# A change to a kernel

A Trainium2 kernel in raw Bass. Each change is traced through the code before it is run; then its result is given, and at the end why.

## The inputs

From the reference program:

~~~python
D_MODEL = 1024
BATCH = 1
SEQ = 1024
DEPTH = 1
D_SSM = D_MODEL // 2
SSM_GROUP = 16
N_SSM_GROUPS = D_SSM // SSM_GROUP
SSM_STATE = 64
HEAD_DIM = 64
D_ATTN = D_MODEL - D_SSM
N_HEADS = D_ATTN // HEAD_DIM
N_KV_HEADS = 2
GQA = N_HEADS // N_KV_HEADS
D_KV = N_KV_HEADS * HEAD_DIM
D_IN = D_SSM + D_ATTN + 6 * D_KV + 3 * N_HEADS
CMP_BLOCK = 32
CMP_STRIDE = 16
SEL_BLOCK = 64
SEL_TOPK = 16
N_LOCAL_BLOCKS = 2
WINDOW = 512
Q_BLOCK = 128
N_BUCKETS = 32
MAX_DISTANCE = 128
N_GROUPS = 4
EXPERTS_PER_GROUP = 8
TOPK_EXPERT = 2
D_EXPERT = D_MODEL // 4
EPS = 1e-6
NEG = -1e30
BIG = 1e9
kernel_name = 'hymba_s5_nsa_hier_moe_block'
~~~

The reference program's inputs, by name, type and shape:

~~~text
x: float32 [1, 1024, 1024]
norm1_g: float32 [1, 1024]
norm2_g: float32 [1, 1024]
final_g: float32 [1024]
w_in: float32 [1, 1024, 1816]
w_out: float32 [1, 1024, 1024]
ssm_a_re: float32 [1, 32, 64]
ssm_a_im: float32 [1, 32, 64]
ssm_b_re: float32 [1, 32, 64, 16]
ssm_b_im: float32 [1, 32, 64, 16]
ssm_c_re: float32 [1, 32, 16, 64]
ssm_c_im: float32 [1, 32, 16, 64]
ssm_d: float32 [1, 32, 16]
ssm_log_dt: float32 [1, 32]
ssm_w_glu: float32 [1, 512, 1024]
cmp_pos: float32 [1, 2, 32, 64]
cmp_w1: float32 [1, 2, 32, 64, 64]
cmp_w2: float32 [1, 2, 64, 64]
rel_bias: float32 [32, 8]
router_g_w: float32 [1, 1024, 4]
router_g_b: float32 [1, 4]
router_e_w: float32 [1, 4, 1024, 8]
router_e_b: float32 [1, 4, 8]
exp_w_gate: float32 [1, 4, 8, 1024, 256]
exp_w_up: float32 [1, 4, 8, 1024, 256]
exp_w_down: float32 [1, 4, 8, 256, 1024]
~~~

## The kernel

This version passes the check below. Parts that the changes do not touch are left out, as marked.

~~~python
from contextlib import ExitStack
import numpy as np
import concourse.bass as bass
from concourse import mybir
F32 = mybir.dt.float32
I32 = mybir.dt.int32
ALU = mybir.AluOpType
ACT = mybir.ActivationFunctionType
AX = mybir.AxisListType
P = 128
T = 1024
D = 1024
NT = T // P
KD = D // P
EPS = 1e-6
MASKED = -1e30
GROUPS, GH, STATE, STEPS = 32, 16, 64, 8
GL = GROUPS // 2
CHUNKS = T // STEPS
HEADS, KV, HD = 8, 2, 64
GQA = HEADS // KV
CMP_BLOCK, CMP_STRIDE, WINDOW = 32, 16, 512
NCMP = (T - CMP_BLOCK) // CMP_STRIDE + 1
BUCKETS, MAX_DIST = 32, 128
NEAR = 2 * P
# ... lines 26 to 29 left out
NEAR_W = NEAR + P
# ... lines 31 to 33 left out
BIAS_COLS = NEAR_W + CMP_STRIDE * CMP_Y
def bucket_of(dist):
    half = BUCKETS // 2
# ... lines 37 to 56 left out
    tables = np.concatenate([near, cmp_], 1)
# ... lines 58 to 75 left out
class Chain:
    def __init__(self, eng, sem, n=0):
        self.eng, self.sem, self.n = eng, sem, n
    def __call__(self, ins):
        self.n += 1
        ins.then_inc(self.sem, 1)
        self.eng.wait_ge(self.sem, self.n)
    def note(self, ins):
        self.n += 1
        ins.then_inc(self.sem, 1)
    def sync(self):
        self.eng.wait_ge(self.sem, self.n)
def bc(ap, n, at):
    dims = [list(d) for d in ap.ap]
    dims.insert(at, [0, n])
    return bass.AP(tensor=ap.tensor, offset=ap.offset, ap=dims)
def stage_project(nc, d, m, psum, sem, sb):
    w_view = d["w_in"][0].rearrange("(p k) n -> p k n", k=KD)
    x_view = d["x"][0].rearrange("(i p) n -> i p n", p=P)
# ... lines 95 to 107 stand in the diff
    s5 = {k: sb("s5_" + k, [P, n, GL]) for k, n in
          dict(a=2, dt=1, z=2, e=1, em=1, t=8, cs=2, lam=2, lm=2, den=1, w=2, pw=2 * (STEPS + 1)).items()}
    bri = sb("bri", [P, 2, GL, GH])
    cri = xbuf[:].rearrange("p a b -> p (a b)")[:, 3072:3584].rearrange("p (r g h) -> p r g h", r=2, g=GL)
    tmp = xbuf[:].rearrange("p a b -> p (a b)")[:, 0:GL * (STEPS + 1) * GH]
    tables, tabx = m["early"][0:BUCKETS + 1, 0:BIAS_COLS], m["early"][0:BUCKETS + 1, BIAS_COLS:BIAS_COLS + HEADS]
    rows = m["early"][0:HEADS, BIAS_COLS + HEADS:2 * BIAS_COLS + HEADS]
    fifth = -(-BIAS_COLS // 5)
    pieces = [(c0, min(fifth, BIAS_COLS - c0)) for c0 in range(0, BIAS_COLS, fifth)]
# ... lines 117 to 160 stand in the diff
                c0, w = loads[n]
                sp.wait_ge(mm_done, last_of_load[n - 2] + 1)
                sp.dma_start(wring[:, n % 2, :, 0:w], w_view[:, :, c0:c0 + w]).then_inc(w_loaded[n % 2], 16)
        @block.gpsimd
# ... lines 165 to 170 stand in the diff
                        gp.dma_start(craw[:, ri, t, gh * 64:gh * 64 + 64],
                                     d[name][0, gh * GL + t * 8:gh * GL + t * 8 + 8].rearrange("g h p -> (g h) p")
                                     ).then_inc(s5_in, 16)
            for ri, name in enumerate(("ssm_a_re", "ssm_a_im")):
                gp.dma_start(araw[:, ri].rearrange("l (h p) -> l h p", h=2),
                             d[name][0].rearrange("(h l) p -> l h p", h=2)).then_inc(s5_in, 16)
            for ri, name in enumerate(("ssm_b_re", "ssm_b_im")):
                for gh in range(2):
                    gp.dma_start(bri[gh * 64:gh * 64 + 64, ri],
                                 d[name][0, gh * GL:gh * GL + GL].rearrange("g p h -> p g h")).then_inc(s5_in, 16)
            for gh in range(2):
                src = d["ssm_log_dt"][0, gh * GL:gh * GL + GL]
                gp.dma_start(s5["dt"][gh * 64:gh * 64 + 64, 0], bc(src, 64, 0)).then_inc(s5_in, 16)
            gp.wait_ge(rows_out, 5)
            gp.dma_start(m["bias_rows"], rows).then_inc(rows_stored, 16)
# ... lines 186 to 279 stand in the diff
                    else:
# ... lines 281 to 309 stand in the diff
    mean, u = t[:, 0:w], t[:, w:2 * w]
    chain.note(V.tensor_scalar(mean, ss, 1.0 / D, EPS, ALU.mult, ALU.add))
    chain(V.reciprocal(out, root))
    chain(V.tensor_tensor(u, out, out, ALU.mult))
    chain(V.tensor_tensor(u, u, mean, ALU.mult))
    chain(V.tensor_scalar(u, u, -0.5, 1.5, ALU.mult, ALU.add))
    chain(V.tensor_tensor(out, out, u, ALU.mult))
def s5_parameters(nc, dve, chain, m, s5, bri, cri, tmp, psum, s5_in, raw_t, exp_in, exp_out):
    V = nc.vector
# ... lines 319 to 332 left out
    a, dt, z, e, em, t, cs, lam, lm, den, w = (s5[k] for k in "a dt z e em t cs lam lm den w".split())
    dve.wait_ge(s5_in, 16 * 16)
    dve.sem_inc(exp_in, 1)
    dve.wait_ge(raw_t, 1)
# ... lines 337 to 346 stand in the diff
    c1, c2 = 6.28125, float(np.float32(2 * np.pi - 6.28125))
    c3 = float(2 * np.pi - 6.28125 - c2)
    ts(t[:, 2], t[:, 6], -c1, None, ALU.mult)
    tt(t[:, 2], z[:, 1], t[:, 2], ALU.add)
# ... lines 351 to 360 stand in the diff
    ts(t[:, 0], t[:, 1], -1.0, 1.0, ALU.mult, ALU.add)
# ... lines 362 to 367 left out
    tt(t[:, 0], t[:, 0], em[:, 0], ALU.subtract)
# ... lines 369 to 379 stand in the diff
    chain(V.reciprocal(den[:, 0], den[:, 0]))
    ts(t[:, 1], a[:, 1], -1.0, None, ALU.mult)
# ... lines 382 to 389 stand in the diff
    ts(pw[:, :, 1], lam[:], 1.0, None, ALU.mult)
# ... lines 391 to 407 stand in the diff
        for k in range(STEPS + 1):
# ... lines 409 to 421 stand in the diff
    ts(cs[:, 0], cs[:, 0], 1.0, None, ALU.add)
    def square(z, x, y):
        chain.note(V.tensor_tensor(x, z[:, 0], z[:, 1], ALU.mult))
        tt(y, z[:, 1], z[:, 1], ALU.mult)
        tt(z[:, 0], z[:, 0], z[:, 0], ALU.mult)
        chain.note(V.tensor_tensor(z[:, 0], z[:, 0], y, ALU.subtract))
# ... lines 428 to 438 stand in the diff
        if n < CHUNKS:
            square(cs, t[:, 0], t[:, 1])
def stage_s5(nc, d, m, psum, sem, sb):
    V = nc.vector
    ut = m["ys"][:].rearrange("p a (b c) -> p (a b) c", c=CHUNKS)
    y_sb = m["u"][:].rearrange("p (i a) b -> p i (a b)", i=STEPS)
# ... lines 445 to 456 left out
    tmp = sb("s5b_tmp", [P, 1024])
    skip = sb("skip", [both, GL])
    diag = tmp[0:both, 0:GH]
    dmul = tmp[0:both, 512:512 + GL * GH].rearrange("p (g h) -> p g h", h=GH)
    t_done, t_out = sem("s5_t_done"), [sem("s5_t_out_act"), sem("s5_t_out_dve")]
# ... lines 462 to 465 left out
    taps_done, taps_out, taps_ready, m3_zero, m3_in = (sem(x) for x in ("taps_done", "taps_out", "taps_ready", "m3_zero", "m3_in"))
    skip_in, wglu_in = sem("skip_in"), sem("wglu_in")
    y_done, y_out, yt_done, yt_out = sem("y_done"), sem("y_out"), sem("yt_done"), sem("yt_out")
    glu_done, sig_done, glu_out = sem("glu_done"), sem("sig_done"), sem("glu_out")
    chain_s = sem("s5_chain")
    order = [("in", 0), ("in", 1), ("in", 2), ("scan", 0), ("in", 3), ("in", 4), ("scan", 1), ("back", 0), ("in", 5), ("in", 6),
             ("scan", 2), ("back", 1), ("in", 7), ("scan", 3), ("back", 2), ("back", 3)]
    def in_part(n):
        return tmp[:, (n % 2) * 512:(n % 2) * 512 + 512].rearrange("p (g r c) -> p g r c", g=2, r=2)
    def copy_transposed(eng, copy, n):
        eng.wait_ge(t_done, n + 1)
        dst = (ut[:, 4 * n:4 * n + 4] if n < 8 else
               m1[:, (n - 8) // 4, 4 * ((n - 8) % 4):4 * ((n - 8) % 4) + 4])
        copy(dst, psum[n % 4][:].rearrange("p (g c) -> p g c", g=4)).then_inc(t_out[n % 2], 1)
    with nc.Block() as block:
        @block.sync
        def _(sp):
# ... lines 483 to 494 left out
            for i in range(2):
                for odd in range(2):
                    src = d["cmp_w1"][0, i].rearrange("(l o) e f -> o e l f", o=2)[odd]
# ... lines 498 to 542 left out
        def _(pe):
# ... lines 544 to 548 left out
                    ins = nc.tensor.transpose(psum[n % 4][:, k * P:k * P + P], src, m["ident"])
# ... lines 550 to 608 left out
            for n in range(8):
                if n >= 2:
                    pe.wait_ge(glu_out, n - 1)
                for part in range(2):
                    for k in range(4):
                        c0 = part * 512 + (n // 2) * P
                        ins = nc.tensor.matmul(psum[(2 + n % 2, 4 + n % 2)[part]][:], wglu[:, k, c0:c0 + P],
                                               yt[:, k, (n % 2) * 512:(n % 2) * 512 + 512], start=k == 0, stop=k == 3)
                ins.then_inc(glu_done, 1)
        @block.vector
        def _(dve):
            chain = Chain(dve, chain_s)
            def tt(o, a, b, op):
                chain(V.tensor_tensor(o, a, b, op))
            chain.note(V.memset(bbz, 0.0))
            chain.sync()
            for gh in range(2):
                half = slice(gh * 64, gh * 64 + 64)
# ... lines 627 to 635 left out
            V.tensor_tensor(taps[:, :, 0:GH], taps[:, :, 0:GH], dmul, ALU.add).then_inc(taps_ready, 1)
# ... lines 637 to 652 left out
            def turned_back(n):
                g4 = slice(4 * n, 4 * n + 4)
                t = turned_im[:, n]
                if n == 0:
                    dve.wait_ge(m3_in, 16 * 2 * STEPS)
# ... lines 658 to 663 left out
            for kind, n in order:
                {"in": turned_in, "scan": scans, "back": turned_back}[kind](n)
            for n in range(8):
                dve.wait_ge(yt_done, n + 1)
                dst = yt[:, n // 2].rearrange("p (c i) -> p i c", i=STEPS)[:, 4 * (n % 2):4 * (n % 2) + 4]
                V.tensor_copy(dst, psum[n % 4][:].rearrange("p (i c) -> p i c", i=4)).then_inc(yt_out, 1)
            for n in range(8):
                dve.wait_ge(sig_done, n + 1)
                V.tensor_tensor(m["ys"][:, n // 2, (n % 2) * 512:(n % 2) * 512 + 512], psum[2 + n % 2][:],
                                tmp[:, (n % 2) * 512:(n % 2) * 512 + 512], ALU.mult).then_inc(glu_out, 1)
def stage_compress(nc, d, m, psum, sem, sb):
    V = nc.vector
    rows_d = m["bias_rows"]
    pt = sb("cmp_pt", [P, 2, GQA, P])
    ctm = sb("ctm", [P, HEADS, CMP_TM])
    w1, flipped = m["w1"], m["flipped"]
    win = m["wout"][:].rearrange("p a b -> p (a b)")[:, 0:4096].rearrange("p (i l v n) -> p i l v n", i=2, v=KV, n=NC)
    w2 = sb("w2", [HD, 2, HD])
    posraw = sb("posraw", [2 * CMP_BLOCK, 2, HD])
    hid_b = sb("hid_b", [HD, 2])
# ... lines 684 to 695 left out
    t_done, t_out, pv_done, o_out = sem("c_t_done"), sem("c_t_out"), sem("c_pv_done"), sem("c_o_out")
    scaled, near_zero = sem("c_scaled"), sem("near_zero")
    flip_done, flip_out = sem("flip_done"), sem("flip_out")
    chain_s, act_s = sem("cmp_chain"), sem("cmp_act_chain")
# ... lines 700 to 782 left out
                    ins = nc.tensor.matmul(psum[c % 4][:, h * P:h * P + P], m["qt"][:, h, c * P:c * P + P], kc[:],
                                           start=True, stop=True)
# ... lines 785 to 853 left out
    V = nc.vector
# ... lines 855 to 862 left out
    t_done, t_out, pv_done = sem("t_done2"), [sem("t_out_act"), sem("t_out_dve")], sem("pv_done")
    coef_done, wide_done = sem("coef_done"), sem("wide_done")
    o_out, o_ready = m["o_out"], m["o_ready"]
    chain_s = sem("att_chain")
# ... lines 867 to 872 left out
    parts = [[(v, j) for v in range(KV) for j in range(len(brs))] for _, _, brs in units]
# ... lines 874 to 879 left out
        c, _, brs = units[u]
# ... lines 881 to 969 left out
                        ins = nc.tensor.matmul(psum[2 * v + j][:, 0:k1 - k0], m["qt"][half, i, c * P:c * P + P],
                                               keys[half, k0:k1], start=True, stop=True)
# ... lines 972 to 986 left out
                        ins = nc.tensor.transpose(psum[4 + r % 2][:, n * P:n * P + P], src, m["ident"])
# ... lines 988 to 1081 left out
def stage_out(nc, d, m, psum, sem, sb):
    V = nc.vector
    xn = sb("xn2", [P, 2, D])
    h2t = sb("h2t", [P, 2, KD, P])
    junk = sb("junk", [P, D])
    ss = sb("ss2", [P, NT])
    root = sb("root2", [P, NT])
    rstd = sb("rstd2", [P, NT])
    newton = sb("newton2", [P, 2])
    o_done, x_done, ss_done, root_done = sem("o_done"), sem("x1_done"), sem("ss2_done"), sem("root2_done")
    xn_ready, stored = sem("xn2_ready"), m["xn_stored"]
    t_done, t_out, l_done, l_out = sem("t2_done"), sem("t2_out"), sem("l_done"), sem("l_out")
    chain_s = sem("out_chain")
    xn_rows = m["xn_rows"].rearrange("(i p) n -> i p n", p=P)
    with nc.Block() as block:
        @block.gpsimd
        def _(gp):
            add_branches(nc, gp, m, NT - 1)
        @block.sync
        def _(sp):
            for i in range(NT):
                sp.wait_ge(xn_ready, i + 1)
# ... lines 1104 to 1119 left out
        def _(pe):
# ... lines 1121 to 1129 left out
            def transposes(i):
                pe.wait_ge(x_done, 2 * i + 2)
                for half in range(2):
# ... lines 1133 to 1135 left out
                    for k in range(4):
                        src = m["x1"][:, i, :].rearrange("p (q k) -> p k q", k=KD)[:, 4 * half + k]
                        ins = nc.tensor.transpose(psum[4 + half][:, k * P:k * P + P], src, m["ident"])
# ... lines 1139 to 1151 left out
            for i in range(NT):
# ... lines 1153 to 1159 left out
                route(i)
        @block.vector
        def _(dve):
            chain = Chain(dve, chain_s)
            dve.wait_ge(m["x_in"], 16)
            dve.wait_ge(m["r_in"], 16 * 8)
            def residual(i, half):
                n = 2 * i + half
                dve.wait_ge(o_done, n + 1)
                dst = m["x1"][:, i, half * 512:half * 512 + 512]
                V.tensor_tensor(dst, dst, psum[n % 4], ALU.add).then_inc(x_done, 1)
            def normalise(i):
                inverse_root(nc, chain, rstd[:, i:i + 1], root[:, i:i + 1], ss[:, i:i + 1], newton)
                if i >= 2:
                    dve.wait_ge(stored[i % 2], 16 * (i // 2))
                V.tensor_scalar(xn[:, i % 2], m["x1"][:, i], rstd[:, i:i + 1], None, ALU.mult).then_inc(xn_ready, 1)
# ... lines 1176 to 1179 left out
            def transposed(i):
                if i >= 2:
                    dve.wait_ge(l_done, i - 1)
                for half in range(2):
                    dve.wait_ge(t_done, 2 * i + half + 1)
                    V.tensor_tensor(h2t[:, i % 2, 4 * half:4 * half + 4], psum[4 + half].rearrange("p (k q) -> p k q", k=4),
                                    bc(m["g2"][:, 4 * half:4 * half + 4], P, 2), ALU.mult).then_inc(t_out, 1)
# ... lines 1187 to 1189 left out
            for i in range(NT):
                if i + 1 < NT:
                    dve.wait_ge(root_done, i + 1)
                    normalise(i)
# ... lines 1194 to 1196 left out
                else:
                    transposed(i)
                    dve.wait_ge(root_done, i + 1)
                    normalise(i)
                logits(i)
            dve.wait_ge(l_out, NT)
def stage_route(nc, d, m, psum, sem, sb):
    V = nc.vector
    tiles = E + SLOT_TILES_EXTRA
    s1 = {n: sb("r_" + n, [P, NT]) for n in "gmax gsum l1 l2 x inv ms".split()}
# ... lines 1207 to 1225 left out
    ovid = sb("ovid", [P, 16])
# ... lines 1227 to 1233 stand in the diff
        @block.gpsimd
# ... lines 1235 to 1238 left out
        def _(sp):
            for b in range(2):
                load_gate_up(nc, d, m, sp, b, b)
            sp.dma_start(m["fg"][:], bc(d["final_g"], P, 0)).then_inc(fg_in, 16)
# ... lines 1243 to 1246 left out
        def _(act):
            act.wait_ge(exp_in, 1)
            nc.scalar.activation(gt[:], gt[:], ACT.Exp).then_inc(exp_out, 1)
            nc.scalar.activation(s1["x"][:], s1["x"][:], ACT.Exp).then_inc(exp_out, 1)
        @block.tensor
        def _(pe):
            pe.wait_ge(cum_ready, 1)
            flat = "p i e -> p (i e)"
            nc.tensor.matmul(psum[0][:, 0:NT * E], m["before"], sel[:].rearrange(flat), start=True, stop=False)
            nc.tensor.matmul(psum[0][:, 0:NT * E], m["ones"], cum[:, 0:NT].rearrange(flat), start=False, stop=True)
            nc.tensor.matmul(psum[1][:, 0:E], m["ones"], cum[:, NT], start=True, stop=True).then_inc(pos_done, 1)
# ... lines 1258 to 1261 left out
                                       start=n == 0, stop=n == 2 * NT - 1)
# ... lines 1263 to 1269 stand in the diff
                chain(V.tensor_scalar(o, a, s, s2, op) if op2 is None else V.tensor_scalar(o, a, s, s2, op, op2))
            def reduce(o, a, op):
                chain(V.tensor_reduce(o, a, axis=AX.X, op=op))
            def top(o, l, t, n, best):
                reduce(best, l, ALU.max)
                tt(t, l, bc(best, n, 2), ALU.is_equal)
# ... lines 1276 to 1308 left out
            chain(V.tensor_tensor_scan(ovend[:], m["ones"][:, 0:E], nov[:], 0.0, ALU.mult, ALU.add))
# ... lines 1310 to 1334 left out
            tt(ovt[:], bc(ovend[:], 16, 1), bc(m["row"][:, 0:16], E, 2), ALU.is_le)
# ... lines 1336 to 1339 left out
            dve.wait_ge(list_done, 1)
# ... lines 1341 to 1346 stand in the diff
        src = d[name][0].rearrange("g e (p k) f -> (g e) p k f", k=KD)[bass.ds(e, 1)]
        eng.dma_start(m["wgu"][:, b, :, k * DE:k * DE + DE], src.rearrange("a p k f -> p (a k) f")).then_inc(m["w_in"][b], 16)
def load_down(nc, d, m, eng, e, b):
    src = d["exp_w_down"][0].rearrange("g e (p k) n -> (g e) p k n", k=2)[bass.ds(e, 1)]
    eng.dma_start(m["wd"][:, b], src.rearrange("a p k f -> p (a k) f")).then_inc(m["wd_in"][b], 16)
def stage_experts(nc, d, m, psum, sem, sb):
    V = nc.vector
# ... lines 1354 to 1361 left out
    dst = sb("dst_s", [P, 2], I32)
    s = {n: sem("e_" + n) for n in "x_t x_out gu act hid h_t h_out y_done y_act y_dve tok dst let_go".split()}
    w_in, wd_in = m["w_in"], m["wd_in"]
    x_in = [sem(f"e_x{n}") for n in range(UN)]
# ... lines 1366 to 1375 left out
        nc.gpsimd.tensor_copy(dst[:, p:p + 1], m["dst"][:, bass.ds(col, 1)]).then_inc(s["dst"], 1)
# ... lines 1377 to 1382 left out
        for half in range(2):
# ... lines 1384 to 1387 left out
                ins = nc.tensor.transpose(psum[half][:, k * P:k * P + P], src, m["ident"])
# ... lines 1389 to 1405 left out
        for half in range(2):
# ... lines 1407 to 1422 left out
        for half in range(2):
# ... lines 1424 to 1455 left out
    with nc.Block() as block:
# ... lines 1457 to 1544 left out
        def _(dve):
            dve_x(dve, 0, 0)
            def body(i, n, u, last):
# ... lines 1548 to 1550 left out
                if type(i) is not int or n > 0:
                    at, _, p, rows_out = before(i, n, u)
# ... lines 1553 to 1560 left out
def stage_final(nc, d, m, psum, sem, sb, out):
    V = nc.vector
    yt = sb("yt", [P, 3, 2, D])
    o = sb("o", [P, 2, D])
    junk = sb("junk3", [P, D])
    ss = sb("ss3", [P, NT])
    root = sb("root3", [P, NT])
    rstd = sb("rstd3", [P, NT])
    newton = sb("newton3", [P, 2])
# ... lines 1570 to 1576 stand in the diff
        nc.scalar.wait_ge(inverse_done, i + 1)
        nc.scalar.mul(m["x1"][:, i], m["x1"][:, i], rstd[:, i:i + 1]).then_inc(scaled, 1)
# ... lines 1579 to 1584 left out
    with nc.Block() as block:
        @block.sync
        def _(sp):
            for i in range(NT):
                if i >= 3:
                    sp.wait_ge(x_done, i - 2)
                sp.dma_start(yt[:, i % 3], rows[i]).then_inc(y_in[i % 3], 16)
# ... lines 1592 to 1608 left out
        def _(gp):
            for i in range(NT - 1):
                gp.wait_ge(scaled, i + 1)
                if i >= 2:
                    gp.wait_ge(stored[i % 2], 16 * (i // 2))
# ... lines 1614 to 1620 stand in the diff
                chain(V.scalar_tensor_tensor(x, yt[:, i % 3, 0], c[:, 0:1], x, ALU.mult, ALU.add))
                V.scalar_tensor_tensor(x, yt[:, i % 3, 1], c[:, 1:2], x, ALU.mult, ALU.add).then_inc(x_done, 1)
            add(0)
            for i in range(NT):
                if i + 1 < NT:
                    add(i + 1)
                dve.wait_ge(root_done, i + 1)
                inverse_root(nc, chain, rstd[:, i:i + 1], root[:, i:i + 1], ss[:, i:i + 1], newton)
                dve.sem_inc(inverse_done, 1)
# ... lines 1630 to 1633 left out
def build(nc, d, out):
    with ExitStack() as ctx:
        banks = ctx.enter_context(nc.psum_tensor("banks", [P, 8 * 512], F32))
        psum = [banks[:, i * 512:(i + 1) * 512] for i in range(8)]
        def sem(name):
            return ctx.enter_context(nc.semaphore(name))
# ... lines 1640 to 1645 left out
        consts, at, _ = constants()
        m = {"consts": keep("consts", [P, consts.shape[1]])}
        for name, (c0, w) in at.items():
# ... lines 1649 to 1654 left out
        m["dst"] = keep("dst", [P, E + SLOT_TILES_EXTRA], I32)[:]
        m["tok"] = keep("tok", [P, E + SLOT_TILES_EXTRA], I32)[:]
        m["bias_rows"] = nc.dram_tensor("bias_rows", (HEADS, BIAS_COLS), F32, kind="Internal").ap()
# ... lines 1658 to 1663 stand in the diff
# ... lines 1664 to 1678 left out
            before = used
# ... lines 1680 to 1727 left out
    consts, _, tables = constants()
# ... lines 1729 to 1736 left out
~~~

## The check

Each version is built for the chip and then run in the instruction-level simulator with its race detector on. The run must end, and the outputs must be finite and agree with the reference within bounds. A version can fail by a data race, a semaphore race, a deadlock, NaN or inf, wrong values, a read of memory that it has not written, or a refusal by the build. The simulator fills memory that was never written with NaN and refuses most reads of bytes that still belong to an earlier tile. The race detector takes semaphore waits and drains, with what follows from them, as order. Queue order serves between TensorE's matmuls and transposes, except in the row-tile case below; on another engine it does not order a compute instruction's write after an earlier compute instruction's read, whatever the distance. It also counts as data races, when nothing orders them, two engines on one PSUM bank and 32-partition quadrant, reads included; two matmuls from different row tiles of one tiling mode into one bank and quadrant; and two Pool instructions in which different Q7 cores both read or both write the same 16 partitions, the cores being counted from each operand's start partition. A wait on an engine's compute instruction covers its earlier compute instructions. Most reads of SBUF or PSUM bytes last written under another tensor's name are refused, padding included.

## Change 1, to the kernel above

~~~diff
--- before.py
+++ after.py
@@ -95,13 +95,16 @@
     ht = m["x1"]
     wring = sb("wring", [P, 2, KD, 512])
     xbuf = m["ys"]
-    x_tile = [(m["ys"], m["qt"])[i // 4][:, i % 4] for i in range(NT)]
+    late = m["u"][:].rearrange("p g n -> p (g n)").rearrange("p (i n) -> p i n", i=4)
+    x_tile = [(m["ys"], late)[i // 4][:, i % 4] for i in range(NT)]
     junk = wring[:, 1, 0:4, :].rearrange("p (t k) n -> p t (k n)", t=2)
     g1 = sb("g1", [P, KD])
     ss = sb("ss", [P, NT])
     rstd = sb("rstd", [P, NT])
     root = sb("root", [P, NT])
-    newton = sb("newton", [P, 4])
+    newton = sb("newton", [P, NT])
+    scale, diag = m["pt1"][:, 0:T], m["pt1"][:, T:T + 4 * P].rearrange("p (i q) -> p i q", i=4)
+    by_step = sb("scale_step", [P, STEPS])
     m2 = m["m2"][:].rearrange("p r g n -> p (r g n)")
     craw = m2[:, 0:4 * P].rearrange("p (r t n) -> p r t n", r=2, t=2)
     araw = m2[0:16, 4 * P:6 * P].rearrange("p (r n) -> p r n", r=2)
@@ -117,44 +120,39 @@
     tab_in, masked_in = sem("tab_in"), sem("masked_in")
     rows_done, rows_out, rows_stored = sem("rows_done"), sem("rows_out"), sem("rows_stored")
     x_in = [sem(f"x_pair{n}_in") for n in range(NT // 2)]
-    root_done = sem("root_done")
-    ss_done, inverse_done, xn_ready = sem("ss_done"), sem("inverse_done"), [sem("xn_even_ready"), sem("xn_odd_ready")]
+    ss_done, root_done, inverse_done = sem("ss_done"), sem("root_done"), sem("inverse_done")
+    diag_ready, scale_done, scale_out = sem("diag_ready"), sem("scale_done"), sem("scale_out")
+    step_done, step_out = sem("step_done"), sem("step_out")
     t_done, t_out = sem("t_done"), sem("t_out")
     w_loaded = [sem("w_even"), sem("w_odd")]
     consts_in, s5_in = sem("consts_in"), sem("s5_in")
-    mm_done, mm_out = sem("mm_done"), sem("mm_out")
+    mm_done, f_out, tok_out = sem("mm_done"), sem("f_out"), sem("tok_out")
     raw_t = sem("raw_t")
     exp_in, exp_out = sem("exp_in"), sem("exp_out")
-    chain_s = sem("project_chain")
-    w_dmas = [HEADS, 1, HEADS + 1, 2]
+    chain_s = m["chain_s"]
+    w_dmas = [8, 1, 9, 2]
     loads = [(512, 512), (1024, 512), (1536, 280), (0, 512)]
-    steps = []
-    for n in range(4):
-        steps += [("f", 0, n * P, m["qt"][:, n, :])]
-    steps += [("f", 1, 0, m["kct"][:]), ("f", 1, P, m["vct"][:]), ("f", 1, 2 * P, m["kst"][:])]
-    steps += [("t", 1, i, None) for i in range(NT)]
-    steps += [("f", 2, 0, m["kwt"][:])]
-    steps += [("t", 2, i, None) for i in range(NT)]
-    steps += [("t", 3, i, None) for i in range(STEPS)]
-    jobs = []
-    for kind, load, n, dst in steps:
-        if kind == "f":
-            jobs += [(kind, load, n, half, dst[..., half * 512:half * 512 + 512]) for half in range(2)]
-        else:
-            jobs += [(kind, load, n, 0, None)]
+    jobs = [("f", 0, n, half, m["qt"][:, n, half * 512:half * 512 + 512]) for half in range(2) for n in range(4)]
+    for load, firsts, toks in ((1, ("kct", "vct", "kst"), NT), (2, ("kwt",), NT), (3, (), STEPS)):
+        jobs += [("f", load, n * P, half, m[name][:, half * 512:half * 512 + 512]) for n, name in enumerate(firsts)
+                 for half in range(2)]
+        jobs += [("t", load, i, 0, None) for i in range(toks)]
     last_of_load = [max(k for k, job in enumerate(jobs) if job[1] == load) for load in range(4)]
+    count = {kind: [sum(job[0] == kind for job in jobs[:k + 1]) for k in range(len(jobs))] for kind in "ft"}
     with nc.Block() as block:
         @block.sync
         def _(sp):
-            for i in range(NT):
-                if i == 2:
-                    sp.dma_start(m["consts"][:], d["consts"]).then_inc(consts_in, 16)
-                    sp.dma_start(g1[:], d["norm1_g"][0].rearrange("(p k) -> p k", k=KD)).then_inc(consts_in, 16)
+            sp.dma_start(x_tile[0], x_view[0]).then_inc(x_in[0], 16)
+            sp.dma_start(m["consts"][:], d["consts"]).then_inc(consts_in, 16)
+            sp.dma_start(g1[:], d["norm1_g"][0].rearrange("(p k) -> p k", k=KD)).then_inc(consts_in, 16)
+            for i in range(1, 4):
                 sp.dma_start(x_tile[i], x_view[i]).then_inc(x_in[i // 2], 16)
-            for h in range(HEADS):
-                c0 = (h % GQA) * P + (h // GQA) * HD
-                sp.dma_start(wring[:, 0, :, c0:c0 + HD], w_view[:, :, loads[0][0] + h * HD:loads[0][0] + h * HD + HD]
-                             ).then_inc(w_loaded[0], 16)
+            for n in range(4):
+                for v in range(KV):
+                    h, c0 = v * GQA + n, n * P + v * HD
+                    sp.dma_start(wring[:, 0, :, c0:c0 + HD], w_view[:, :, loads[0][0] + h * HD:loads[0][0] + h * HD + HD]
+                                 ).then_inc(w_loaded[0], 16)
+                sp.dma_start(x_tile[4 + n], x_view[4 + n]).then_inc(x_in[2 + n // 2], 16)
             sp.wait_ge(ss_done, NT)
             sp.dma_start(wring[:, 1], w_view[:, :, loads[1][0]:loads[1][0] + 512]).then_inc(w_loaded[1], 16)
             for n in (2, 3):
@@ -165,6 +163,7 @@
         def _(gp):
             gp.dma_start(tables, d["tables"]).then_inc(tab_in, 16)
             gp.dma_start(tabx[0:BUCKETS], d["rel_bias"]).then_inc(tab_in, 16)
+            gp.wait_ge(x_in[1], 32)
             for ri, name in enumerate(("ssm_c_re", "ssm_c_im")):
                 for t in range(2):
                     for gh in range(2):
@@ -186,94 +185,119 @@
             gp.wait_ge(rows_stored, 16)
         @block.scalar
         def _(act):
-            def copy_row(n):
-                c0, w = pieces[n]
+            def square(i):
+                act.wait_ge(x_in[i // 2], 32)
+                if i >= 2:
+                    act.wait_ge(ss_done, i - 1)
+                nc.scalar.activation(junk[:, i % 2], x_tile[i], ACT.Square, accum_out=ss[:, i:i + 1]).then_inc(ss_done, 1)
+            def roots(h):
+                act.wait_ge(ss_done, 4 * h + 4)
+                nc.scalar.activation(root[:, 4 * h:4 * h + 4], ss[:, 4 * h:4 * h + 4], ACT.Sqrt, bias=m["eps"], scale=1.0 / D
+                                     ).then_inc(root_done, 1)
+            def scale_row(h):
+                act.wait_ge(scale_done, h + 1)
+                nc.scalar.copy(scale[:, h * 512:h * 512 + 512], psum[3]).then_inc(scale_out, 1)
+            for i in range(4):
+                square(i)
+            act.wait_ge(consts_in, 32)
+            roots(0)
+            square(4)
+            square(5)
+            scale_row(0)
+            square(6)
+            square(7)
+            roots(1)
+            scale_row(1)
+            act.wait_ge(exp_in, 1)
+            nc.scalar.activation(s5["dt"][:], s5["dt"][:], ACT.Exp).then_inc(exp_out, 1)
+            act.wait_ge(exp_in, 2)
+            nc.scalar.activation(s5["e"][:], s5["z"][:, 0:1], ACT.Exp).then_inc(exp_out, 1)
+            nc.scalar.activation(s5["t"][:, 1:2], s5["t"][:, 0:1], ACT.Tanh).then_inc(exp_out, 1)
+            nc.scalar.activation(s5["t"][:, 4:6], s5["t"][:, 2:4], ACT.Sin).then_inc(exp_out, 1)
+            for n, (c0, w) in enumerate(pieces):
                 act.wait_ge(rows_done, n + 1)
-                nc.scalar.copy(rows[:, c0:c0 + w], psum[4 + n % 4][0:HEADS, 0:w]).then_inc(rows_out, 1)
-            act.wait_ge(consts_in, 32)
-            for q in range(NT // 2 + 1):
-                if q < NT // 2:
-                    act.wait_ge(x_in[q], 32)
-                    for i in (2 * q, 2 * q + 1):
-                        nc.scalar.activation(junk[:, i % 2], x_tile[i], ACT.Square, accum_out=ss[:, i:i + 1]).then_inc(ss_done, 1)
-                    act.wait_ge(ss_done, 2 * q + 2)
-                    nc.scalar.activation(root[:, 2 * q:2 * q + 2], ss[:, 2 * q:2 * q + 2], ACT.Sqrt, bias=m["eps"],
-                                         scale=1.0 / D).then_inc(root_done, 1)
-                if q:
-                    i = 2 * q - 1
-                    act.wait_ge(inverse_done, q)
-                    nc.scalar.mul(x_tile[i], x_tile[i], rstd[:, i:i + 1]).then_inc(xn_ready[1], 1)
-                    copy_row(q - 1)
-            copy_row(4)
+                nc.scalar.copy(rows[:, c0:c0 + w], psum[2][0:HEADS, 0:w]).then_inc(rows_out, 1)
+                if n in (1, 3):
+                    h = n // 2
+                    act.wait_ge(step_done, h + 1)
+                    nc.scalar.copy(by_step[:, 4 * h:4 * h + 4], psum[3].rearrange("p (j q) -> p j q", j=4)[:, :, 0]
+                                   ).then_inc(step_out, 1)
+            act.wait_ge(rows_stored, 16)
+            act.wait_ge(inverse_done, 2)
+            act.wait_ge(step_out, 2)
             for k, (kind, load, n, half, dst) in enumerate(jobs):
+                if kind == "f":
+                    continue
                 bank = psum[4 + k % 4]
-                if k == 0:
-                    act.wait_ge(exp_in, 1)
-                    nc.scalar.activation(s5["dt"][:], s5["dt"][:], ACT.Exp).then_inc(exp_out, 1)
-                if k == 2:
-                    act.wait_ge(exp_in, 2)
-                    nc.scalar.activation(s5["e"][:], s5["z"][:, 0:1], ACT.Exp).then_inc(exp_out, 1)
-                if k == 4:
-                    nc.scalar.activation(s5["t"][:, 1:2], s5["t"][:, 0:1], ACT.Tanh).then_inc(exp_out, 1)
-                    nc.scalar.activation(s5["t"][:, 4:6], s5["t"][:, 2:4], ACT.Sin).then_inc(exp_out, 1)
-                if k == last_of_load[0] + 1:
-                    act.wait_ge(rows_stored, 16)
                 act.wait_ge(mm_done, k + 1)
-                if kind == "f":
-                    negated = (load, n) in ((1, 2 * P), (2, 0))
-                    ins = nc.scalar.mul(dst, bank[:], HD ** -0.5 if load == 0 else -1.0 if negated else 1.0)
-                elif load == 1:
-                    ins = nc.scalar.copy(m["vs"][:, n], bank[:, 0:P])
+                if load == 1:
+                    ins = nc.scalar.mul(m["vs"][:, n], bank[:, 0:P], rstd[:, n:n + 1])
                 elif load == 2:
-                    nc.scalar.activation(m["gates"][:, n], bank[:, P:P + 24], ACT.Sigmoid)
-                    ins = nc.scalar.copy(m["vw"][:, n], bank[:, 0:P])
+                    nc.scalar.activation(m["gates"][:, n], bank[:, P:P + 24], ACT.Sigmoid, scale=rstd[:, n:n + 1])
+                    ins = nc.scalar.mul(m["vw"][:, n], bank[:, 0:P], rstd[:, n:n + 1])
                 else:
-                    ins = nc.scalar.copy(m["u"][:].rearrange("p g (j h) -> p j g h", j=STEPS)[:, n],
-                                         bank[:].rearrange("p (g h) -> p g h", h=GH))
-                ins.then_inc(mm_out, 1)
+                    ins = nc.scalar.mul(m["u"][:].rearrange("p g (j h) -> p j g h", j=STEPS)[:, n],
+                                        bank[:].rearrange("p (g h) -> p g h", h=GH), by_step[:, n:n + 1])
+                ins.then_inc(tok_out, 1)
         @block.tensor
         def _(pe):
-            pe.wait_ge(tab_in, 32)
-            pe.wait_ge(masked_in, 1)
+            def x_transposes(i):
+                pe.wait_ge(x_in[i // 2], 32)
+                for half in range(2):
+                    n = 2 * i + half
+                    if n >= 3:
+                        pe.wait_ge(t_out, n - 2)
+                    for k in range(4):
+                        src = x_tile[i].rearrange("p (q k) -> p k q", k=KD)[:, 4 * half + k]
+                        ins = nc.tensor.transpose(psum[n % 3][:, k * P:k * P + P], src, m["ident"])
+                    ins.then_inc(t_done, 1)
+            def scale_row(h):
+                pe.wait_ge(diag_ready, 4 * h + 4)
+                if h:
+                    pe.wait_ge(scale_out, h)
+                nc.tensor.matmul(psum[3], m["ones"], diag.rearrange("p i q -> p (i q)"), start=True, stop=True
+                                 ).then_inc(scale_done, 1)
+            def raw_parameters():
+                pe.wait_ge(s5_in, 16 * 16)
+                pe.wait_ge(t_out, 16)
+                for ri in range(2):
+                    for t in range(2):
+                        nc.tensor.transpose(psum[0][:, (2 * ri + t) * P:(2 * ri + t + 1) * P], craw[:, ri, t], m["ident"])
+                for ri in range(2):
+                    ins = nc.tensor.transpose(psum[1][:, ri * 16:ri * 16 + 16], araw[:, ri], m["ident"][0:16, 0:16])
+                ins.then_inc(raw_t, 1)
             def bias_row(n):
                 c0, w = pieces[n]
-                if n == 4:
-                    pe.wait_ge(rows_out, 1)
-                nc.tensor.matmul(psum[4 + n % 4][0:HEADS, 0:w], tabx, tables[:, c0:c0 + w], start=True, stop=True
+                if n == 0:
+                    pe.wait_ge(tab_in, 32)
+                    pe.wait_ge(masked_in, 1)
+                else:
+                    pe.wait_ge(rows_out, n)
+                nc.tensor.matmul(psum[2][0:HEADS, 0:w], tabx, tables[:, c0:c0 + w], start=True, stop=True
                                  ).then_inc(rows_done, 1)
-            bias_row(0)
-            pe.wait_ge(consts_in, 32)
-            for i in range(NT):
-                pe.wait_ge(xn_ready[i % 2], i // 2 + 1)
-                for half in range(2):
-                    n = 2 * i + half
-                    if n >= 4:
-                        pe.wait_ge(t_out, n - 3)
-                    for k in range(4):
-                        src = x_tile[i].rearrange("p (q k) -> p k q", k=KD)[:, 4 * half + k]
-                        ins = nc.tensor.transpose(psum[n % 4][:, k * P:k * P + P], src, m["ident"])
-                    ins.then_inc(t_done, 1)
-                if i % 2:
-                    bias_row(i // 2 + 1)
-            pe.wait_ge(s5_in, 16 * 16)
-            pe.wait_ge(t_out, 16)
-            for ri in range(2):
-                for t in range(2):
-                    nc.tensor.transpose(psum[0][:, (2 * ri + t) * P:(2 * ri + t + 1) * P], craw[:, ri, t], m["ident"])
-            for ri in range(2):
-                ins = nc.tensor.transpose(psum[1][:, ri * 16:ri * 16 + 16], araw[:, ri], m["ident"][0:16, 0:16])
-            ins.then_inc(raw_t, 1)
-            pe.wait_ge(rows_out, 5)
-            for k, (kind, load, n, half, dst) in enumerate(jobs):
+            def by_steps(h):
+                pe.wait_ge(scale_out, 2)
+                if h:
+                    pe.wait_ge(step_out, 1)
+                for j in range(4):
+                    src = scale.rearrange("p (c j) -> p j c", j=STEPS)[:, 4 * h + j]
+                    ins = nc.tensor.transpose(psum[3][:, j * P:j * P + P], src, m["ident"])
+                ins.then_inc(step_done, 1)
+            def job(k):
+                kind, load, n, half, dst = jobs[k]
                 bank, slot = psum[4 + k % 4], wring[:, load % 2]
-                if k == 0 or jobs[k - 1][1] != load:
+                if load == 0 and half == 0:
+                    pe.wait_ge(w_loaded[0], 32 * (n + 1))
+                if load and jobs[k - 1][1] != load:
                     pe.wait_ge(w_loaded[load % 2], 16 * w_dmas[load])
                 if k >= 4:
-                    pe.wait_ge(mm_out, k - 3)
+                    before = jobs[k - 4][0]
+                    pe.wait_ge(f_out if before == "f" else tok_out, count[before][k - 4])
                 for c in range(KD):
                     flags = dict(start=c == 0, stop=c == KD - 1)
                     if kind == "f":
-                        ins = nc.tensor.matmul(bank[:], slot[:, c, n:n + P], ht[:, c, half * 512:half * 512 + 512], **flags)
+                        c0 = n * P if load == 0 else n
+                        ins = nc.tensor.matmul(bank[:], slot[:, c, c0:c0 + P], ht[:, c, half * 512:half * 512 + 512], **flags)
                     elif load == 3:
                         tok = ht[:, c, :].rearrange("p (c j) -> p j c", j=STEPS)[:, n]
                         ins = nc.tensor.matmul(bank[:], tok, slot[:, c, :], **flags)
@@ -281,29 +305,79 @@
                         c0, w = (3 * P, P) if load == 1 else (P, P + 24)
                         ins = nc.tensor.matmul(bank[:, 0:w], ht[:, c, n * P:n * P + P], slot[:, c, c0:c0 + w], **flags)
                 ins.then_inc(mm_done, 1)
+            pe.wait_ge(consts_in, 32)
+            for i in range(4):
+                x_transposes(i)
+            pe.wait_ge(t_out, 8)
+            job(0)
+            scale_row(0)
+            x_transposes(4)
+            x_transposes(5)
+            job(1)
+            x_transposes(6)
+            x_transposes(7)
+            job(2)
+            scale_row(1)
+            raw_parameters()
+            job(3)
+            pe.wait_ge(t_out, 16)
+            for k in range(4, len(jobs)):
+                job(k)
+                if k < 9:
+                    bias_row(k - 4)
+                if k in (5, 7):
+                    by_steps(k // 2 - 2)
         @block.vector
         def _(dve):
             chain = Chain(dve, chain_s)
             V = nc.vector
-            def normalise(q):
-                i = 2 * q
-                dve.wait_ge(root_done, q + 1)
-                inverse_root(nc, chain, rstd[:, i:i + 2], root[:, i:i + 2], ss[:, i:i + 2], newton)
+            def transposed(i):
+                for half in range(2):
+                    n = 2 * i + half
+                    dve.wait_ge(t_done, n + 1)
+                    V.tensor_tensor(ht[:, 4 * half:4 * half + 4, i * P:i * P + P],
+                                    psum[n % 3][:].rearrange("p (k q) -> p k q", k=4),
+                                    bc(g1[:, 4 * half:4 * half + 4], P, 2), ALU.mult).then_inc(t_out, 1)
+            def inverses(h):
+                four = slice(4 * h, 4 * h + 4)
+                dve.wait_ge(root_done, h + 1)
+                inverse_root(nc, chain, rstd[:, four], root[:, four], ss[:, four], newton)
                 dve.sem_inc(inverse_done, 1)
-                V.tensor_scalar(x_tile[i], x_tile[i], rstd[:, i:i + 1], None, ALU.mult).then_inc(xn_ready[0], 1)
+                if h:
+                    dve.wait_ge(scale_done, h)
+                for i in range(4):
+                    V.tensor_scalar(diag[:, i], m["ident"], rstd[:, 4 * h + i:4 * h + i + 1], None, ALU.mult).then_inc(diag_ready, 1)
+            def scaled(k):
+                kind, load, n, half, dst = jobs[k]
+                if load:
+                    dve.wait_ge(rows_stored, 16)
+                else:
+                    dve.wait_ge(scale_out, half + 1)
+                dve.wait_ge(mm_done, k + 1)
+                negated = (load, n) in ((1, 2 * P), (2, 0))
+                V.scalar_tensor_tensor(dst, psum[4 + k % 4], HD ** -0.5 if load == 0 else -1.0 if negated else 1.0,
+                                       scale[:, half * 512:half * 512 + 512], ALU.mult, ALU.mult).then_inc(f_out, 1)
             V.memset(tabx[BUCKETS:BUCKETS + 1], MASKED).then_inc(masked_in, 1)
             dve.wait_ge(consts_in, 32)
-            normalise(0)
-            for q in range(NT // 2):
-                if q + 1 < NT // 2:
-                    normalise(q + 1)
-                for n in range(4 * q, 4 * q + 4):
-                    i, half = n // 2, n % 2
-                    dve.wait_ge(t_done, n + 1)
-                    V.tensor_tensor(ht[:, 4 * half:4 * half + 4, i * P:i * P + P],
-                                    psum[n % 4][:].rearrange("p (k q) -> p k q", k=4),
-                                    bc(g1[:, 4 * half:4 * half + 4], P, 2), ALU.mult).then_inc(t_out, 1)
-            s5_parameters(nc, dve, chain, m, s5, bri, cri, tmp, psum, s5_in, raw_t, exp_in, exp_out)
+            for i in range(4):
+                transposed(i)
+            inverses(0)
+            transposed(4)
+            transposed(5)
+            scaled(0)
+            transposed(6)
+            transposed(7)
+            inverses(1)
+            parts = s5_parameters(nc, dve, chain, m, s5, bri, cri, tmp, psum, s5_in, raw_t, exp_in, exp_out)
+            next(parts, None)
+            for k in range(1, len(jobs)):
+                if jobs[k][0] == "f":
+                    scaled(k)
+                    for _ in range(2):
+                        next(parts, None)
+            for _ in parts:
+                pass
+            m["chained"] = chain.n
 def inverse_root(nc, chain, out, root, ss, t):
     V = nc.vector
     w = ss.shape[1]
@@ -337,10 +411,12 @@
     chain(V.tensor_copy(cri.rearrange("p r g h -> p (r g h)"), psum[0][:]))
     chain(V.tensor_copy(a[:].rearrange("p r g -> p (r g)"), psum[1][:, 0:32]))
     dve.wait_ge(exp_out, 1)
+    yield
     tt(z[:, 0], a[:, 0], dt[:, 0], ALU.mult)
     tt(z[:, 1], a[:, 1], dt[:, 0], ALU.mult)
     ts(t[:, 0], z[:, 0], 0.5, 0.5, ALU.mult, ALU.min)
     ts(t[:, 0], t[:, 0], -0.5, None, ALU.max)
+    yield
     rounder = 1.5 * 2.0 ** 23
     ts(t[:, 6], z[:, 1], 1.0 / (2 * np.pi), rounder, ALU.mult, ALU.add)
     ts(t[:, 6], t[:, 6], rounder, None, ALU.subtract)
@@ -351,10 +427,12 @@
     for c in (c2, c3):
         ts(t[:, 7], t[:, 6], -c, None, ALU.mult)
         tt(t[:, 2], t[:, 2], t[:, 7], ALU.add)
+    yield
     ts(t[:, 2], t[:, 2], 3.1415925, -3.1415925, ALU.min, ALU.max)
     ts(t[:, 3], t[:, 2], 0.5, None, ALU.mult)
     dve.sem_inc(exp_in, 1)
     dve.wait_ge(exp_out, 4)
+    yield
     tt(cs[:, 0], t[:, 5], t[:, 5], ALU.mult)
     ts(cs[:, 0], cs[:, 0], -2.0, None, ALU.mult)
     ts(cs[:, 1], t[:, 4], 1.0, None, ALU.mult)
@@ -369,11 +447,13 @@
     tt(t[:, 0], t[:, 0], t[:, 1], ALU.mult)
     tt(em[:, 0], em[:, 0], t[:, 0], ALU.add)
     ts(e[:, 0], em[:, 0], 1.0, None, ALU.add)
+    yield
     tt(lm[:, 0], e[:, 0], cs[:, 0], ALU.mult)
     tt(lm[:, 0], lm[:, 0], em[:, 0], ALU.add)
     tt(lm[:, 1], e[:, 0], cs[:, 1], ALU.mult)
     ts(lam[:, 0], lm[:, 0], 1.0, None, ALU.add)
     ts(lam[:, 1], lm[:, 1], 1.0, None, ALU.mult)
+    yield
     tt(den[:, 0], a[:, 0], a[:, 0], ALU.mult)
     tt(t[:, 0], a[:, 1], a[:, 1], ALU.mult)
     tt(den[:, 0], den[:, 0], t[:, 0], ALU.add)
@@ -382,8 +462,10 @@
     cmul(w[:, 0], w[:, 1], lm[:, 0], lm[:, 1], a[:, 0], t[:, 1], t[:, 0])
     tt(w[:, 0], w[:, 0], den[:, 0], ALU.mult)
     tt(w[:, 1], w[:, 1], den[:, 0], ALU.mult)
+    yield
     tb = tmp[:, 0:GL * GH].rearrange("p (g h) -> p g h", g=GL)
     cmul(m["bbar"][:, 0], m["bbar"][:, 1], bri[:, 0], bri[:, 1], bc(w[:, 0], GH, 2), bc(w[:, 1], GH, 2), tb)
+    yield
     pw = s5["pw"][:].rearrange("p (r k) g -> p r k g", r=2)
     chain(V.memset(pw[:, 0, 0], 1.0))
     chain(V.memset(pw[:, 1, 0], 0.0))
@@ -391,17 +473,24 @@
     for k in (1, 2, 4):
         cmul(pw[:, 0, k + 1:2 * k + 1], pw[:, 1, k + 1:2 * k + 1], pw[:, 0, 1:k + 1], pw[:, 1, 1:k + 1],
              bc(pw[:, 0, k], k, 1), bc(pw[:, 1, k], k, 1), tmp[:, 0:k * GL].rearrange("p (k g) -> p k g", k=k))
+    yield
     t4 = tmp[:, 0:GL * STEPS * GH].rearrange("p (g j h) -> p g j h", g=GL, j=STEPS)
     o = m["m1t"][:].rearrange("p r g (j h) -> p r g j h", j=STEPS)
     def m1_product(out, p_part, b_part):
         for j in range(STEPS):
             chain.note(V.tensor_tensor(out[:, :, j], bc(pw[:, p_part, STEPS - 1 - j], GH, 2), m["bbar"][:, b_part], ALU.mult))
         chain.sync()
+    yield
     m1_product(o[:, 0], 0, 0)
+    yield
     m1_product(t4, 1, 1)
+    yield
     tt(o[:, 0], o[:, 0], t4, ALU.subtract)
+    yield
     m1_product(o[:, 1], 0, 1)
+    yield
     m1_product(t4, 1, 0)
+    yield
     tt(o[:, 1], o[:, 1], t4, ALU.add)
     t5 = tmp.rearrange("p (g k h) -> p g k h", g=GL, k=STEPS + 1)
     def c_product(out, p_part, c_part):
@@ -409,13 +498,20 @@
             chain.note(V.tensor_tensor(out[:, :, k], bc(pw[:, p_part, k], GH, 2), cri[:, c_part], ALU.mult))
         chain.sync()
     q = m["m2"][:].rearrange("p r g (k h) -> p r g k h", k=STEPS + 1)
+    yield
     c_product(q[:, 0], 0, 0)
+    yield
     c_product(t5, 1, 1)
+    yield
     tt(q[:, 0], q[:, 0], t5, ALU.subtract)
+    yield
     c_product(q[:, 1], 1, 0)
+    yield
     c_product(t5, 0, 1)
+    yield
     tt(q[:, 1], q[:, 1], t5, ALU.add)
     ts(q[:, 1], q[:, 1], -1.0, None, ALU.mult)
+    yield
     tt(m["rho"][:], e[:, 0], e[:, 0], ALU.mult)
     tt(m["rho"][:], m["rho"][:], m["rho"][:], ALU.mult)
     tt(m["rho"][:], m["rho"][:], m["rho"][:], ALU.mult)
@@ -428,11 +524,13 @@
         chain(V.tensor_scalar(z[:, 1], x, 2.0, None, ALU.mult))
     for _ in range(3):
         square(cs, t[:, 0], t[:, 1])
+    yield
     turn = m["turn"]
     chain.note(V.memset(turn[:, 0, :, 0:1], 1.0))
     chain(V.memset(turn[:, 1, :, 0:1], 0.0))
     n = 1
     while n < CHUNKS:
+        yield
         cmul(turn[:, 0, :, n:2 * n], turn[:, 1, :, n:2 * n], turn[:, 0, :, 0:n], turn[:, 1, :, 0:n],
              bc(cs[:, 0], n, 2), bc(cs[:, 1], n, 2), tmp[:, 0:GL * n].rearrange("p (g c) -> p g c", g=GL))
         n *= 2
@@ -1227,7 +1325,7 @@
     row_hot = sb("row_hot", [P, 2 * NT, P])
     tile_hot = sb("tile_hot", [P, 2 * NT, tiles])
     list_f = sb("list_f", [P, tiles])
-    chain_s, exp_in, exp_out = sem("route_chain"), sem("r_exp_in"), sem("r_exp_out")
+    chain_s, exp_in, exp_out = m["chain_s"], sem("r_exp_in"), sem("r_exp_out")
     zeroed, fg_in = sem("xg_zeroed"), sem("fg_in")
     cum_ready, pos_done, hot_ready, list_done = sem("cum_ready"), sem("pos_done"), sem("hot_ready"), sem("list_done")
     with nc.Block() as block:
@@ -1263,7 +1361,7 @@
             ins.then_inc(list_done, 1)
         @block.vector
         def _(dve):
-            chain = Chain(dve, chain_s)
+            chain = Chain(dve, chain_s, m["chained"])
             def tt(o, a, b, op):
                 chain(V.tensor_tensor(o, a, b, op))
             def ts(o, a, s, op, s2=None, op2=None):
@@ -1341,6 +1439,7 @@
             ts(list_f[:], psum[2][:, 0:tiles], float(DUMMY), ALU.add)
             chain(V.tensor_copy(m["dst"], list_f[:]))
             ts(m["tok"], m["dst"], 1, ALU.arith_shift_right)
+            m["chained"] = chain.n
 UN = 4
 def load_gate_up(nc, d, m, eng, e, b):
     for k, name in enumerate(("exp_w_gate", "exp_w_up")):
@@ -1570,7 +1669,7 @@
     y_in = [sem(f"y_in{n}") for n in range(3)]
     x_done, ss_done, root_done, o_done, stored = sem("x2_done"), sem("ss3_done"), sem("root3_done"), sem("o_done3"), [sem("out_even"), sem("out_odd")]
     inverse_done, scaled, last_done = sem("inverse_done3"), sem("scaled"), sem("last_done")
-    chain_s = sem("final_chain")
+    chain_s = m["chain_s"]
     rows = m["y_rows"].rearrange("(i p k) n -> i p k n", p=P, k=2)
     out_rows = out[0].rearrange("(i p) n -> i p n", p=P)
     def scale(i):
@@ -1614,7 +1713,7 @@
                 nc.gpsimd.tensor_tensor(o[:, i % 2], m["x1"][:, i], m["fg"][:], ALU.mult).then_inc(o_done, 1)
         @block.vector
         def _(dve):
-            chain = Chain(dve, chain_s)
+            chain = Chain(dve, chain_s, m["chained"])
             def add(i):
                 x, c = m["x1"][:, i], m["coef"][:, i]
                 dve.wait_ge(y_in[i % 3], 16 * (i // 3 + 1))
@@ -1658,6 +1757,7 @@
         m["xn_rows"] = nc.dram_tensor("xn_rows", (T, D), F32, kind="Internal").ap()
         m["y_rows"] = nc.dram_tensor("y_rows", (2 * T, D), F32, kind="Internal").ap()
         m["wout_in"], m["x_in"], m["r_in"] = sem("wout_in"), sem("x_back_in"), sem("router_in")
+        m["chain_s"] = sem("chain")
         m["xn_stored"] = [sem("xn_even_stored"), sem("xn_odd_stored")]
         m["w_in"], m["wd_in"] = [sem(f"e_w{n}") for n in range(UN)], [sem(f"e_wd{n}") for n in range(UN)]
         with ExitStack() as most:
~~~

### Trace

1. The diff in order.
   - Project buffers: x tiles 4..7 move from `m["qt"]` to `m["u"]`. `newton` becomes [P, 8]. `scale` and `diag` sit in `m["pt1"]`, and `by_step` is new.
   - Semaphores: `xn_ready` and `mm_out` go. `diag_ready`, `scale_done`, `scale_out`, `step_done`, `step_out`, `f_out` and `tok_out` come. `chain_s` is shared.
   - Jobs: load 0 is ordered by half and then by n.
   - SP: loads are re-interleaved, with pairs of `wring[:, 0]` DMAs between x tiles 4..7.
   - Pool: waits `x_in[1]` before the S5 loads.
   - ACT: squares, two root groups, scale rows, exps, bias rows in bank 2, step copies in bank 3, then token jobs.
   - PE: transposes in banks 0..2, scale in bank 3, jobs in banks 4..7.
   - DVE: `transposed`, `inverses`, `scaled`, and `s5_parameters` as a generator.
   - Route and final: the chain count is continued through `m["chained"]`.

2. Do the new x homes collide? Tiles 4..7 in `m["u"]` are overwritten by ACT only for load 3, after `mm_done` for jobs that follow every x transpose on PE. ACT's own squares are covered by `act.wait_ge(ss_done, 4 * h + 4)` with h=1. `cri` and `tmp` overlay tiles 0..3. DVE writes `cri` after `raw_t`, which PE raises after those transposes, and after `root_done` 2, which follows all eight squares. Both overlays close.

3. Transposes use bank n%3. At n=3 the wait is `t_out` 1 and the previous user is n=0. At n=8 the wait is 6 and the previous user is 5. At n=15 the wait is 13 and the previous user is 12. `raw_parameters` takes banks 0 and 1 after `t_out` 16, and bias rows take bank 2 after the same count. In bank 2, row n waits `rows_out` n. Closed.

4. Bank 3: scale row 1 waits `scale_out` 1, step group 0 waits `scale_out` 2, and step group 1 waits `step_out` 1. Each reader on ACT waits `scale_done` or `step_done`. `diag` is rewritten for h=1 after `dve.wait_ge(scale_done, h)`, which is 1. All eight `diag_ready` increments are by DVE, and PE waits 4 and then 8. Increments 5..8 follow `scale_done` 1, which follows PE's wait of 4. Closed.

5. Is the matmul arithmetic kept? The ones matrix times the four diagonals gives rstd of each token, broadcast over partitions. `scaled` multiplies feature-major columns by it. `by_steps` transposes columns 8c+j, so partition c holds rstd of token 8c+j, matching `ht` viewed as `(c j)`. The scalar operand for vs, vw and gates is `rstd[:, n:n+1]`, matching rows of token tile n. `inverse_root` at w=4 uses t[:, 0:8] of the 8 columns. `scalar_tensor_tensor` has one PSUM tensor and one SBUF tensor, which the Trainium skill's PSUM page allows. Values hold.

6. Job banks: k uses bank 4+k%4 and waits on the counter of the kind of job k-4. At k=4 it waits `f_out` 1, and at k=8 `f_out` 5. For a token predecessor it waits `tok_out` at that job's own count. Each counter has one incrementing engine. Closed.

7. Is there a deadlock? PE: job 0, scale row 0 (needs `inverses(0)`, which needs `t_out` 8 and `root_done` 1), transposes 4 and 5, job 1, transposes 6 and 7, job 2, scale row 1, raw parameters, job 3. DVE: transposed 4 and 5, `scaled(0)`, transposed 6 and 7, `inverses(1)`, first S5 part. Transposes 6 wait on banks freed by transposed 4 and 5, and `scaled(0)` waits job 0 and `scale_out` 1, both earlier. ACT reaches the exps after scale row 1. `exp_out` 4 precedes any bias copy. Job 8 needs `scaled(4)`, which has no row wait. Then `rows_out` 5 lets Pool store and raise `rows_stored`. No cycle.

8. Generator order: each f job after job 0 consumes two parts, and `for _ in parts: pass` would drain any rest. The chain is issued by DVE alone, and route and final start from `m["chained"]`, set at the end of each earlier user. With `Chain(dve, chain_s, m["chained"])` the first wait is the stored total plus one. The count agrees.

9. Left: the SP weight loads. SP issues, for n in 0..3, two DMAs `wring[:, 0, :, c0:c0 + HD]` with `.then_inc(w_loaded[0], 16)`, plus an x tile. No `sp.wait_ge` stands before `sp.wait_ge(ss_done, NT)`, so all eight weight DMAs can be in flight. The total is 128. In the earlier version PE waited `16 * w_dmas[0]` = 128, the full total.

10. Now job 0 has `pe.wait_ge(w_loaded[0], 32 * (n + 1))`. Values: job 0 waits 32, job 1 waits 64, job 2 waits 96, job 3 waits 128. Does 32 mean that heads 0 and 4 (columns 0:64 and 64:128) have landed? The increments are sixteen per DMA from engines that finish independently. The Trainium skill's DMA page says that completion is not FIFO per issuing engine, and that two DMAs in flight on one semaphore let later early completions fill an earlier count. With eight in flight, 32 can be met by increments from the pairs for n=1..3, while a partition of columns 0:128 is still being written.

11. Could another wait order the pairs? PE's earlier waits are `consts_in` 32, `x_in[0]` 32, `x_in[1]` 32 and `t_out` 8. None concerns a `wring[:, 0]` DMA, and none holds SP back between pairs. For job 1, `x_in[2]` (tiles 4 and 5) came first, and tile 5's load stands behind pairs 0 and 1 on the queue. Only job 3's 128 is a complete count. The suspicion stands for job 0.

12. Of the remaining shared DMA counts, `x_in[i // 2]` is waited at 32 with two DMAs in all, `consts_in` at 32 with two, `tab_in` at 32 with two, `s5_in` at 256 with sixteen. Load 2 waits 144 on `w_loaded[0]`, its total. Each is a full total. Whether `pt1` overlaps another early buffer is decided in left-out lines.

13. Weighing: the one fault found is job 0's partial wait on `w_loaded[0]`. Different DMAs' increments can meet the count 32 on every schedule that keeps the queue full. The unordered read of `wring[:, 0]` by job 0 is the same fault seen as a data race, but the ambiguous wait itself is met first. The forecast is a semaphore race at the first job's wait.

Verdict before the run: it fails with a semaphore race (chance of passing: 10 in 100).

### Result

The version failed with a semaphore race.

~~~text
SemaphoreRace: PE (I-258) waits for semaphore $135 w_even >= 32, which can be met by SP (I-58) (incremented it to 16), SP (I-59) (incremented it to 32) and also by SP (I-67) (incremented it to 112), SP (I-68) (incremented it to 128): on hardware the wait may pass after either.
~~~

## Trying a fix

Step 10 found it: $135 `w_even` is `w_loaded[0]`, its wait of 32 is job 0's, I-58 and I-59 load heads 0 and 4, I-67 and I-68 heads 3 and 7. The cure to try gives each early wait a whole count; existing semaphores can supply these.

~~~diff
--- before.py
+++ after.py
@@ -131,5 +131,7 @@
     exp_in, exp_out = sem("exp_in"), sem("exp_out")
     chain_s = m["chain_s"]
-    w_dmas = [8, 1, 9, 2]
+    w_dmas = [2, 1, 3, 2]
+    pair_in = [w_loaded[0], x_in[2], x_in[3], x_in[3]]
+    x_count = [32, 32, 64, 96]
     loads = [(512, 512), (1024, 512), (1536, 280), (0, 512)]
     jobs = [("f", 0, n, half, m["qt"][:, n, half * 512:half * 512 + 512]) for half in range(2) for n in range(4)]
@@ -152,5 +154,5 @@
                     h, c0 = v * GQA + n, n * P + v * HD
                     sp.dma_start(wring[:, 0, :, c0:c0 + HD], w_view[:, :, loads[0][0] + h * HD:loads[0][0] + h * HD + HD]
-                                 ).then_inc(w_loaded[0], 16)
+                                 ).then_inc(pair_in[n], 16)
                 sp.dma_start(x_tile[4 + n], x_view[4 + n]).then_inc(x_in[2 + n // 2], 16)
             sp.wait_ge(ss_done, NT)
@@ -187,5 +189,5 @@
         def _(act):
             def square(i):
-                act.wait_ge(x_in[i // 2], 32)
+                act.wait_ge(x_in[i // 2], x_count[i // 2])
                 if i >= 2:
                     act.wait_ge(ss_done, i - 1)
@@ -243,5 +245,5 @@
         def _(pe):
             def x_transposes(i):
-                pe.wait_ge(x_in[i // 2], 32)
+                pe.wait_ge(x_in[i // 2], x_count[i // 2])
                 for half in range(2):
                     n = 2 * i + half
@@ -287,6 +289,6 @@
                 kind, load, n, half, dst = jobs[k]
                 bank, slot = psum[4 + k % 4], wring[:, load % 2]
-                if load == 0 and half == 0:
-                    pe.wait_ge(w_loaded[0], 32 * (n + 1))
+                if k == 0:
+                    pe.wait_ge(w_loaded[0], 16 * w_dmas[0])
                 if load and jobs[k - 1][1] != load:
                     pe.wait_ge(w_loaded[load % 2], 16 * w_dmas[load])
~~~

Job 0 waits for both DMAs of its pair. The `x_in[2]` and `x_in[3]` waits, now 64 and 96, cover the other pairs before jobs 1 to 3. Load 2 is issued after `mm_done` 8, and its wait of 48 is whole, the total of the three DMAs on `w_loaded[0]`. No semaphore is added. A wrong count would deadlock, but all printed waiters are changed. The larger risk is a second fault, such as an overlap in `pt1` decided in left-out lines. Chance of passing: 80 in 100.

The patched version passed the check.

The pass confirms that whole counts cure the fault; it was not run on a chip. Job 0 still waits only for pair 0 and job 1 only for pairs 0 and 1, but job 2 follows the `x_in[3]` wait of 96 and so all eight loads, pair 3 included, which it does not read. Squares and transposes of tiles 4 and 5 wait for pair 1 too, those of 6 and 7 for pairs 2 and 3, more order than they need. "A wrong count would deadlock" holds only for one set too high; one too low could race.

## Why change 1 failed

The rule that decides the case is in the message and in the Trainium skill's DMA page: DMAs in flight on one semaphore can fill each other's counts, so only the full count says that the data has landed. Before the change PE waited for the full 128 on these loads. A chip would be exposed as well: the DMA page reports partitions read stale on trn2 with this pattern. This kernel was not run there.

The trace in hindsight. Step 10 decided it, with partial thresholds against eight unordered DMAs; for job 0, step 11 closed the other waits that might have ordered them. The open doubt in step 12, whether `pt1` overlaps another early buffer, rested on left-out lines. The patched version leaves `scale` and `diag` where they were and passed, so the check found no fault there. The message names the semaphore and not a data race, as step 13 ranked them.

To carry over. When one wait for a full DMA total is split into partial waits so that work starts sooner, check whether the DMAs behind each threshold are the only ones in flight on that semaphore; if not, and no other wait orders them, a partial count does not identify which DMA has landed.
